# A change to a kernel

A Trainium2 kernel in raw Bass. Each change is traced through the code before it is run; then its result is given, and at the end why.

## The inputs

From the reference program:

~~~python
D_MODEL = 2048
BATCH = 1
SEQ = 256
DEPTH = 1
SSM_WIDTH = D_MODEL // 2
SSM_GROUP = 16
SSM_GROUPS = SSM_WIDTH // SSM_GROUP
SSM_STATE = 64
ATTN_WIDTH = D_MODEL - SSM_WIDTH
HEAD_DIM = 128
N_HEADS = ATTN_WIDTH // HEAD_DIM
DILATED_BRANCHES = ((128, 1), (512, 4), (2048, 16))
FFN_HIDDEN = ((8 * D_MODEL + 3 * 256 - 1) // (3 * 256)) * 256
IN_PROJ_WIDTH = SSM_WIDTH + 3 * ATTN_WIDTH
N_MOD = 6
DT_MIN = 1e-3
DT_MAX = 1e-1
NORM_EPS = 1e-6
MASK_VALUE = -1e30
GRID_W = 64
MEM_LEN = 256
EPS = 1e-6
NA_HEADS = 8
NA_HEAD_DIM = 128
NA_WIDTH = NA_HEADS * NA_HEAD_DIM
NA_ROWS_MAX = 8
NA_COLS = 16
MLA_HEADS = 8
MLA_Q_RANK = 512
MLA_KV_RANK = 256
MLA_NOPE_DIM = 128
MLA_ROPE_DIM = 64
MLA_V_DIM = 128
MLA_QK_DIM = MLA_NOPE_DIM + MLA_ROPE_DIM
MLA_WIDTH = MLA_HEADS * MLA_V_DIM
ROPE_THETA = 10000.0
Q_BLOCK = 128
D_MIX = NA_WIDTH + MLA_WIDTH
IN_WIDTH = 3 * NA_WIDTH + MLA_Q_RANK + MLA_KV_RANK + MLA_ROPE_DIM
X_HEADS = 4
X_HEAD_DIM = D_MODEL // X_HEADS
def setup_inputs(seed=0):
    out = dict(first_inputs(seed))
    for name, value in second_inputs(seed + 1).items():
        if name != "x":
            out[name + "_2"] = value
    return out
def setup_inputs(seed=0):
    import zlib
    import numpy as np
    out = dict(_drawn_inputs(seed))
    spreads = {}
    factors = {'norm1_w': 8.0,
     'ssm_a_re': 64.0,
     'ssm_a_im': 43.096,
     'ssm_log_dt': 60.272,
     'ssm_b_re': 60.352,
     'ssm_b_im': 64.0,
     'ssm_c_re': 60.232,
     'ssm_c_im': 64.0,
     'q_norm_w': 8.0,
     'k_norm_w': 8.0,
     'norm2_w': 7.186,
     'q_norm_2': 7.149,
     'kv_norm_2': 4.162,
     'na_out_norm_2': 5.143,
     'mla_out_norm_2': 5.336,
     'ln_mem_2': 8.0,
     'mem_norm_2': 8.0,
     'ln_ffn_2': 5.092,
     'final_norm_2': 8.068}
    for name, (base, spread) in spreads.items():
        noise = np.random.default_rng([zlib.crc32(name.encode()), seed]).standard_normal(out[name].shape)
        drawn = base * np.exp(spread * noise) if base else spread * noise
        out[name] = __import__('jax').numpy.asarray(drawn.astype(out[name].dtype))
    for name, factor in factors.items():
        out[name] = (out[name] * factor).astype(out[name].dtype)
    return out
~~~

## The kernel

This version passes the check below. Parts that the changes do not touch are left out, as marked.

~~~python
from contextlib import ExitStack
import concourse.bass as bass
from concourse import mybir
from concourse.alu_op_type import AluOpType as ALU
F32 = mybir.dt.float32
F32R = mybir.dt.float32r
BF16 = mybir.dt.bfloat16
ACT = mybir.ActivationFunctionType
AX = mybir.AxisListType
P = 128
D = 2048
S = 256
RT = S // P
KD = D // P
CW = 512
# ... lines 16 to 19 left out
SSM_W = 1024
GROUPS, GC, NST = 64, 16, 64
STILES = GROUPS * NST // P
HEADS, HD = 8, 128
X_HEADS, XHD = 4, 512
XKT = XHD // P
# ... lines 26 to 32 left out
NOPE, ROPE, VD = 128, 64, 128
HROPE = ROPE // 2
QK = NOPE + ROPE
# ... lines 36 to 44 left out
MAGIC = 12582912.0
# ... lines 46 to 75 left out
PAR = {n: i for i, n in enumerate(
    "dt ard mag th k r sin sh sh2 phl den rden cos nr ni t1 t2 zr zi".split())}
def build(nc, A, out):
    with ExitStack() as ctx:
# ... lines 80 to 82 left out
        def sb(name, offset, shape, dt=F32):
            count = 1
            for n in shape[1:]:
                count *= n
            assert offset + count * (2 if dt == BF16 else 4) <= size, name
            return nc.alloc_sbuf_tensor_at(name, shape, dt, offset=base + offset)
        KB = 1024
# ... lines 90 to 132 left out
        PH = 155 * KB + 512
# ... lines 134 to 146 left out
        mult = sb("mult", PH + 42 * KB, [P, RT, S])
        bt = [sb(f"bt{c}", PH + 4 * KB * c, [P, 8, P]) for c in range(2)]
        ct = [sb(f"ct{c}", PH + (8 + 4 * c) * KB, [P, 8, P]) for c in range(2)]
        bb = [sb(f"bb{c}", PH + (16 + 4 * c) * KB, [P, STILES, 2 * GC]) for c in range(2)]
        bn = [sb(f"bn{c}", PH + (24 + 2 * c) * KB, [P, STILES, GC]) for c in range(2)]
        cn = [sb(f"cn{c}", PH + (28 + 2 * c) * KB, [P, 8, NST]) for c in range(2)]
        cc = [sb(f"cc{c}", PH + (40 + 4 * c) * KB, [P, 8, P]) for c in range(2)]
# ... lines 154 to 163 stand in the diff
        SP_ = 144 * KB
# ... lines 165 to 173 stand in the diff
        gate1_b = sb("gate1_b", PH + 24 * KB, [P, D])
        act_hi = sb("act_hi", PH, [P, 16, S], F32R)
        act_lo = sb("act_lo", PH + 16 * KB, [P, 16, S], F32R)
        fg = sb("fg", PH + 32 * KB, [P, RT, CW])
        rtmp = sb("rtmp", PH + 40 * KB, [P, RT, CW])
        wide_b = sb("wide_b", PH + 44 * KB, [P, D])
        proj2 = sb("proj2", PH, [P, RT, IN2])
# ... lines 181 to 190 left out
        bank = [ctx.enter_context(nc.psum_tensor(f"bank{i}", [P, CW], F32)) for i in range(8)]
# ... lines 192 to 197 left out
        def sem(name):
            return ctx.enter_context(nc.semaphore(name))
        landed = [sem(f"landed{s}") for s in range(RING)]
        hi_done = sem("hi_done")
        lo_done = sem("lo_done")
        used = sem("used")
        acc_free = [sem(f"acc_free{p}") for p in range(2)]
        x_upd = sem("x_upd")
        gated = sem("gated")
        ada_full = sem("ada_full")
        ada_free = [sem(f"ada_free{b}") for b in range(2)]
        adast_free = [sem(f"adast_free{b}") for b in range(2)]
        kvst_free = [sem(f"kvst_free{b}") for b in range(2)]
        nt_sq = [sem("nt_sq0"), sem("nt_sq1")]
        nt_var, nt_rstd, nt_xn, nt_tp, nt_full, nt_hi, nt_out = (
            sem(n) for n in ("nt_var", "nt_rstd", "nt_xn", "nt_tp", "nt_full", "nt_hi", "nt_out"))
        tp_done, tp_out = sem("tp_done"), sem("tp_out")
        (at_t, at_qk, at_rope, at_s, at_sb, at_mx, at_m, at_e, at_pm, at_r, at_pt, at_pc, at_o, at_y) = (
            sem(n) for n in ("at_t", "at_qk", "at_rope", "at_s", "at_sb", "at_mx", "at_m", "at_e", "at_pm", "at_r",
                             "at_pt", "at_pc", "at_o", "at_y"))
        ld = {n: sem("ld_" + n) for n in (
            "x", "mem", "vec", "c", "mrow0", "mrow1", "masks", "spar", "sdt", "sb", "sc", "iota", "gate1", "gate2",
            "rpb0", "rpb1", "rpb2", "toep", "bias0", "bias1", "na_const", "xk", "xv", "final", "parity", "gstore")}
        (s_id, s_half, s_vec, s_vcol, s_csil, s_ct, s_cT, s_ccol, s_mod, s_modT, s_modc, s_qk, s_qkv, s_qkr, s_qkn,
         s_kr, s_zero, s_fin, s_out) = (
# ... lines 223 to 233 stand in the diff
            return (sa_hi[:, k, :], sa_lo[:, k, :]) if k < 8 else (s2_hi[:, k - 8, :], s2_lo[:, k - 8, :])
        def vec(name, k=0):
            return vcol[:, VAT[name] + k:VAT[name] + k + 1]
        def chunks_out(eng, q):
            eng.wait_ge(acc_free[0], 2 + 2 * ((q + 1) // 2))
            eng.wait_ge(acc_free[1], 2 + 2 * (q // 2))
        NTSRC = {
# ... lines 241 to 249 left out
        NTSCALE = {"mem": "mem_norm_2", "hmix": "ln_mix_2", "cq": "q_norm_2", "ckv": "kv_norm_2",
# ... lines 251 to 257 left out
        VSRC = {
# ... lines 259 to 262 left out
        YDST = {"dil": QKSRC["dil"][0], "na": QKSRC["na"][0], "mla": QKSRC["mla"][0],
                "cross": lambda t, h: xq[:, t, h * XHD:h * XHD + XHD]}
        block = ctx.enter_context(nc.Block())
        def bcast(ap, *dims):
            return bass.AP(ap.tensor, ap.offset, [list(ap.ap[0])] + [list(d) for d in dims])
# ... lines 268 to 283 left out
        def _(sp_):
            sp_.dma_start(mem[:, :, :], A["mem_2"].rearrange("b (t p) n -> p (b t) n", p=P)).then_inc(ld["mem"], 16)
            sp_.dma_start(crow[:, :], A["c"].rearrange("b (k p) -> (b k) p", p=P)).then_inc(ld["c"], 16)
            for name, k in VECS:
                w = A[name]
                flat = bass.AP(w.tensor, w.offset, [[P, k], [1, P]])
                sp_.dma_start(vrow[VAT[name]:VAT[name] + k, :], flat).then_inc(ld["vec"], 16)
# ... lines 291 to 294 left out
            def load(blk, j, w, k, kt, col, cols):
                u = 4 * blk + j
                sp_.wait_ge(lo_done, u + 1)
                sp_.dma_start(raw[j % RING][:, 0:kt, 0:cols], w[:, k:k + kt, bass.ds(col, cols)])\
                   .then_inc(landed[j % RING], 16)
            def load_chunk(blk, j, w, col, units=4, cols=CW, kt=UK, k0=0):
                for n in range(units):
                    load(blk, j + n, w, k0 + n * kt, kt, col, cols)
# ... lines 303 to 350 left out
            load_chunk(UNIT0["in2"] // 4 + 6, 4, w, 7 * CW, cols=IN2 - 7 * CW)
            w = kview("w_uq_2")
            for c in range(4):
                load_chunk(UNIT0["uq"] // 4, c, w, c * 2 * QK, units=1, cols=2 * QK)
# ... lines 355 to 370 left out
        def _(pool):
# ... lines 372 to 402 left out
            for n, name in enumerate(("ssm_a_re", "ssm_a_im")):
# ... lines 404 to 406 left out
            pool.dma_start(dtr[64:96, :], A["ssm_log_dt"].rearrange("d (t g) -> (d t) g", g=2)).then_inc(ld["sdt"], 16)
            for n, name in enumerate(("ssm_b_re", "ssm_b_im")):
                a = A[name]
                pool.dma_start(bn[n][:, :, :], bass.AP(a.tensor, a.offset, [[GC, P], [P * GC, STILES], [1, GC]]))\
                    .then_inc(ld["sb"], 16)
            for n, name in enumerate(("ssm_c_re", "ssm_c_im")):
                a = A[name]
# ... lines 414 to 419 stand in the diff
                .then_inc(ld["gate1"], 16)
            power(STAT0["h2"])
            pool.dma_start(wide_b[:, :], bass.AP(scr_gate.tensor, scr_gate.offset + 48 * P, [[0, P], [1, D]]))\
                .then_inc(ld["gate2"], 16)
            power(STAT0["hmix"])
            pool.wait_ge(x_upd, 2 + 2 * 16)
            pool.memset(zrow[:, :], 0.0).then_inc(s_zero, 1)
# ... lines 427 to 455 left out
            for h in range(HEADS):
# ... lines 457 to 460 left out
                pool.tensor_tensor(bias[b][:, :, :], bias[b][:, :, :], bcast(colmask[:, :], [0, RT], [1, S]), ALU.add)\
# ... lines 462 to 478 left out
        def _(pe):
            pe.sem_inc(used, RING)
            pe.sem_inc(ff_tp, 2)
            def split_ready(u):
                pe.wait_ge(lo_done, u + RING + 1)
            def chunk(blk, j, half_q, c, units=4, cols=CW, kt=UK, stat=sa, k0=0, before=()):
                pair = c % 2
                pe.wait_ge(acc_free[pair], 2 * (half_q + c // 2) + 2)
                for n in range(units):
                    s = (j + n) % RING
                    split_ready(4 * blk + j + n)
                    for kk in range(kt):
# ... lines 491 to 495 left out
                        for t in range(RT):
                            o = bank[2 * pair + t][:, 0:cols]
                            rows = slice(t * P, t * P + P)
                            pe.matmul(o, shi[:, rows], whi[s][:, kk, 0:cols], start=first, stop=False)
                            pe.matmul(o, shi[:, rows], wlo[s][:, kk, 0:cols], start=False, stop=False)
                            mm = pe.matmul(o, slo[:, rows], whi[s][:, kk, 0:cols], start=False, stop=last)
                    mm.then_inc(used, 1)
            def ada_chunk(blk, j, half_a, a):
                b = a % 2
                pe.wait_ge(ada_free[b], half_a + a // 2 + 1)
                for n in range(4):
                    s = (j + n) % RING
                    split_ready(4 * blk + j + n)
                    for kk in range(UK):
# ... lines 510 to 512 left out
                        mm = pe.matmul(bank[6 + b][:, :], two, wlo[s][:, kk, :], start=False, stop=(k == KD - 1))
                    mm.then_inc(used, 1)
            def turn_pair(name, j):
# ... lines 516 to 522 left out
                for kk in range(2):
                    for t in range(RT):
                        src = xn[n % 2][:, t, kk * P:kk * P + P] if stat else NTSRC[name](t, (2 * j + kk) * P, P)
                        mm = pe.transpose(bank[4 + n % 2][:, kk * S + t * P:kk * S + t * P + P], src, ident[:, :])
                mm.then_inc(nt_tp, 1)
# ... lines 528 to 530 left out
            def turn_on_the_way(pairs, ahead):
                def step(p):
                    for q, (name, m) in enumerate(pairs):
                        if q - ahead[q] == p or (p == 0 and q - ahead[q] < 0):
                            turn_pair(name, m)
                    name, m = pairs[p]
                    pe.wait_ge(nt_out, PAIR0[name] + m + 1)
                return {2 * p: (lambda p=p: step(p)) for p in range(len(pairs))}
            def eight(name):
                return turn_on_the_way([(name, m) for m in range(8)], [2] * 8)
            def turn_plain(src, pairs, n0):
                for j in range(pairs):
# ... lines 543 to 545 left out
                    for kk in range(2):
                        for t in range(RT):
                            mm = pe.transpose(bank[6 + n % 2][:, kk * S + t * P:kk * S + t * P + P],
                                              src(t, (2 * j + kk) * P), ident[:, :])
                    mm.then_inc(tp_done, 1)
# ... lines 551 to 591 left out
            def head_turn(kind, n):
# ... lines 593 to 601 left out
                if kind == "cross":
                    for kt in range(XKT):
                        for t in range(RT):
                            mm = pe.transpose(bank[kt // 2][:, kt % 2 * S + t * P:kt % 2 * S + t * P + P],
                                              xq[:, t, h * XHD + kt * P:h * XHD + kt * P + P], ident[:, :])
                    mm.then_inc(at_t, 1)
                    return
                for w, src in enumerate(QKSRC[kind]):
                    for t in range(RT):
                        mm = pe.transpose(bank[b][:, w * S + t * P:w * S + t * P + P], src(t, h), ident[:, :])
                if kind == "mla":
                    for t in range(RT):
                        mm = pe.transpose(bank[6 + b][0:ROPE, (2 + t) * P:(3 + t) * P],
                                          q_mla[:, t, h, NOPE:QK], ident[:, :])
                mm.then_inc(at_t, 1)
            def head_scores(kind, n):
# ... lines 618 to 623 left out
                for t in range(RT):
                    rows = slice(t * P, t * P + P)
                    o = bank[2 + b][:, t * S:t * S + S]
                    if kind == "cross":
                        for kt in range(XKT):
                            mm = pe.matmul(o, xqT[:, kt, rows], xkT[:, h * XKT + kt, :], start=(kt == 0),
                                           stop=(kt == XKT - 1))
                    else:
                        mm = pe.matmul(o, qkT[b][:, 0, rows], qkT[b][:, 1, :], start=True, stop=(kind != "mla"))
                        if kind == "mla":
                            mm = pe.matmul(o, rT[b][:, rows], krT[:, :], start=False, stop=True)
                mm.then_inc(at_s, 1)
            def head_turn_p(kind, n):
# ... lines 637 to 643 left out
                for t in range(RT):
                    for kt in range(RT):
                        mm = pe.transpose(bank[4 + b][:, kt * S + t * P:kt * S + t * P + P],
                                          sp[b][:, t, kt * P:kt * P + P], ident[:, :])
                mm.then_inc(at_pt, 1)
            def head_values(kind, n):
# ... lines 650 to 657 left out
                for t in range(RT):
                    o = bank[6 + t][:, :] if kind == "cross" else bank[6 + b][:, t * P:t * P + P]
                    for kt in range(RT):
                        mm = pe.matmul(o, pT[b][:, kt, t * P:t * P + P], VSRC[kind](kt, h), start=(kt == 0),
                                       stop=(kt == RT - 1))
                mm.then_inc(at_o, 1)
# ... lines 664 to 682 left out
            pe.wait_ge(ss_par, 1)
            pe.transpose(bank[6][:, 0:96], srow[:, :], ident[0:96, 0:96]).then_inc(ss_parT, 1)
            for m in range(8):
                src, n = (bb, m // 2) if m < 4 else (cc, (m - 4) // 2)
                pe.wait_ge(ss_bb, n + 1 if m < 4 else n + 3)
                if m >= 2:
                    pe.wait_ge(ss_btc, m - 1)
                for q in range(4):
                    k = 4 * (m % 2) + q
                    s = bb[n][:, 4 * k:4 * k + 4, :] if m < 4 else cc[n][:, k, :]
                    mm = pe.transpose(bank[4 + m % 2][:, q * P:q * P + P], s, ident[:, :])
                mm.then_inc(ss_btp, 1)
            pe.wait_ge(ss_btc, 8)
# ... lines 696 to 719 stand in the diff
                pe.wait_ge(acc_free[c], 2 * (CHUNK0["glu"] // 2) + 2)
                split_ready(UNIT0["glu"] + 2 * c + 1)
                for m in range(4):
                    o = bank[2 * c + m // 2][:, m % 2 * S:m % 2 * S + S]
                    cols = slice(m * P, m * P + P)
                    for k in range(8):
                        s, kk = 2 * c + k // UK, k % UK
                        pe.matmul(o, whi[s][:, kk, cols], sa_hi[:, k, :], start=(k == 0), stop=False)
                        pe.matmul(o, whi[s][:, kk, cols], sa_lo[:, k, :], start=False, stop=False)
                        mm = pe.matmul(o, wlo[s][:, kk, cols], sa_hi[:, k, :], start=False, stop=(k == 7))
                mm.then_inc(used, 2)
# ... lines 731 to 733 left out
            def ffn(stage, f0, norm):
                blk, hq = UNIT0[stage] // 4, CHUNK0[stage] // 2
                def turn_hidden(f, free):
                    pe.wait_ge(acc_free[1], free)
                    for hf in range(2):
                        pe.wait_ge(ff_lo, 2 * f + hf + 1)
                        for kk in range(2):
                            for t in range(RT):
                                mm = pe.transpose(bank[4 + hf][:, kk * S + t * P:kk * S + t * P + P],
                                                  fg[:, t, (2 * hf + kk) * P:(2 * hf + kk) * P + P], ident[:, :])
                        mm.then_inc(ff_tp, 1)
# ... lines 745 to 769 left out
            chunk(UNIT0["in2"] // 4 + 6, 4, CHUNK0["in2"] // 2 + 3, 1, cols=IN2 - 7 * CW)
# ... lines 771 to 773 left out
            for c in range(4):
                chunk(UNIT0["uq"] // 4, c, CHUNK0["uq"] // 2, c, units=1, cols=2 * QK)
# ... lines 776 to 781 left out
            for t in range(RT):
                mm = pe.transpose(bank[7][0:ROPE, (2 + t) * P:(3 + t) * P], kr[:, t, :], ident[:, :])
            mm.then_inc(s_krt, 1)
# ... lines 785 to 798 left out
        def _(act):
            for b in range(2):
                act.sem_inc(ada_free[b], 1)
                act.sem_inc(adast_free[b], 16)
                act.sem_inc(kvst_free[b], 16)
            def pump(blk, j):
# ... lines 805 to 810 left out
                act.activation(whi[s][:, :, :], raw[s][:, :, :], ACT.Copy).then_inc(hi_done, 1)
# ... lines 812 to 816 left out
            def norm_turn(name):
# ... lines 818 to 822 left out
                for j in range(k_tiles // 2):
# ... lines 824 to 827 left out
                    if name in ("yatt", "ocross"):
                        act.activation(full[b][:, :, :], bank[4 + b][:, :].rearrange("p (k s) -> p k s", k=2), ACT.Copy)\
                            .then_inc(nt_full, 1)
                        continue
                    for kk in range(2):
                        k = 2 * j + kk
                        o, i = full[b][:, kk, :], bank[4 + b][:, kk * S:kk * S + S]
                        if name in ("h1", "h2"):
                            m, shift = (0, 0) if name == "h1" else (1, 48)
                            ins = act.activation(o, i, ACT.Identity, scale=scol[m][:, k:k + 1],
                                                 bias=modc[:, shift + k:shift + k + 1])
                        else:
                            ins = act.activation(o, i, ACT.Copy, scale=vec(NTSCALE[name], k))
                    ins.then_inc(nt_full, 1)
# ... lines 842 to 852 left out
            def copy_out(blk, j, c, dst, cols=CW):
                unit_used(blk, j)
                act.activation(dst, bank[2 * (c % 2)][:, 0:cols], ACT.Copy).then_inc(acc_free[c % 2], 1)
# ... lines 856 to 860 left out
            def ada_out(blk, j, half_a, a, col):
# ... lines 862 to 864 left out
                act.activation(adast[b][:, :], bank[6 + b][0:2, :], ACT.Copy).then_inc(ada_free[b], 1)
# ... lines 866 to 897 left out
            def turn_plain(pairs, n0, dst):
                for j in range(pairs):
                    n = n0 + j
                    act.wait_ge(tp_done, n + 1)
                    act.activation(dst[:, 2 * j:2 * j + 2, :], bank[6 + n % 2][:, :].rearrange("p (k s) -> p k s", k=2),
                                   ACT.Copy).then_inc(tp_out, 1)
            turn_plain(4, 0, uT)
            def head_in(kind, n):
                b = n % 2
                act.wait_ge(at_t, n + 1)
                if kind == "cross":
                    act.wait_ge(at_s, n)
                    act.activation(xqT[:, 0:2, :], bank[0][:, :].rearrange("p (k s) -> p k s", k=2), ACT.Copy)
                    act.activation(xqT[:, 2:4, :], bank[1][:, :].rearrange("p (k s) -> p k s", k=2), ACT.Copy)\
# ... lines 912 to 915 left out
                if kind == "dil":
                    act.activation(qkT[b][:, 0, :], bank[b][:, 0:S], ACT.Copy, scale=qscol[:, :])
                    act.activation(qkT[b][:, 1, :], bank[b][:, S:2 * S], ACT.Copy).then_inc(at_qk, 1)
                else:
                    act.activation(qkT[b][:, :, :], bank[b][:, :].rearrange("p (k s) -> p k s", k=2), ACT.Copy)\
                        .then_inc(at_qk, 1)
            def head_exp(kind, n):
# ... lines 923 to 927 left out
                for t in range(RT):
                    src = sp[b][:, t, :] if kind in ("dil", "na") else bank[2 + b][:, t * S:t * S + S]
                    scale = {"mla": QK ** -0.5, "cross": XHD ** -0.5}.get(kind, 1.0)
                    acc = {} if kind == "dil" else dict(accum_out=rsum[:, b, t:t + 1])
                    ins = act.activation(sp[b][:, t, :], src, ACT.Exp, bias=negm[:, b, t:t + 1], scale=scale, **acc)
                ins.then_inc(at_e, 1)
            def head_out(kind, n):
# ... lines 935 to 937 left out
                for t in range(RT):
                    o = bank[6 + t][:, :] if kind == "cross" else bank[6 + b][:, t * P:t * P + P]
                    ins = act.activation(YDST[kind](t, h), o, ACT.Copy, scale=rden[:, b, t:t + 1])
                ins.then_inc(at_y, 1)
# ... lines 942 to 957 left out
            def p_(name):
                return par[:, PAR[name], :]
            act.wait_ge(ss_pc, 1)
            act.activation(p_("dt"), scolp[:, 64:96], ACT.Exp).then_inc(ss_exp, 1)
            act.wait_ge(ss_trig, 1)
            act.activation(p_("mag"), p_("ard"), ACT.Exp).then_inc(ss_exp, 1)
            act.wait_ge(ss_trig, 2)
            act.activation(p_("sin"), p_("r"), ACT.Sin)
            act.activation(p_("sh"), p_("r"), ACT.Sin, scale=0.5).then_inc(ss_exp, 1)
            act.wait_ge(ss_exp, 3)
            act.activation(p_("sh2"), p_("sh"), ACT.Square).then_inc(ss_exp, 1)
            for m in range(8):
                act.wait_ge(ss_btp, m + 1)
                dst = (bt if m < 4 else ct)[(m % 4) // 2]
                act.activation(dst[:, 4 * (m % 2):4 * (m % 2) + 4, :],
# ... lines 973 to 987 stand in the diff
                pumps(blk, 2 * c, 2)
                act.wait_ge(used, RING + 4 * blk + 2 * c + 2)
                for m in range(2):
                    act.activation(sig[:, 4 * c + 2 * m:4 * c + 2 * m + 2, :],
                                   bank[2 * c + m][:, :].rearrange("p (k s) -> p k s", k=2), ACT.Sigmoid)\
                        .then_inc(acc_free[c], 1)
# ... lines 994 to 1000 left out
            def hidden_heads(f, k):
                for hf in range(2):
                    act.wait_ge(ff_tp, 2 * f + hf + 3)
                    act.activation(act_hi[:, bass.ds(k + 2 * hf, 2), :],
                                   bank[4 + hf][:, :].rearrange("p (k s) -> p k s", k=2), ACT.Copy).then_inc(ff_hi, 1)
# ... lines 1006 to 1031 left out
            for c in range(2):
                cols = (CW, IN2 - 7 * CW)[c]
                pumps(blk, 4 * c, 4)
                copy_out(blk, 4 * c + 3, c, proj2[:, 0, (6 + c) * CW:(6 + c) * CW + cols], cols)
# ... lines 1036 to 1063 left out
        def _(dve):
            dve.sem_inc(lo_done, RING)
            dve.sem_inc(x_upd, 2)
            dve.sem_inc(ff_lo, 2)
            for p in range(2):
                dve.sem_inc(acc_free[p], 2)
            linked = [0]
            def link(ins):
                linked[0] += 1
                ins.then_inc(link_dve, 1)
                dve.wait_ge(link_dve, linked[0])
            def pump(blk, j):
# ... lines 1076 to 1081 left out
                dve.tensor_tensor(wlo[s][:, :, :], raw[s][:, :, :], whi[s][:, :, :].bitcast(F32), ALU.subtract)\
# ... lines 1083 to 1088 left out
            def stats(name, s, p0, width):
# ... lines 1090 to 1098 left out
                dve.tensor_tensor_reduce(o, src, src, 1.0, 0.0, ALU.mult, ALU.add, ss[:, 1:2]).then_inc(nt_sq[1], 1)
# ... lines 1100 to 1103 left out
                dve.tensor_scalar(var[:, :], ss[:, :], 1.0 / width, EPS, ALU.mult, ALU.add).then_inc(nt_var, 1)
                dve.wait_ge(nt_rstd, s + 1)
            def norm_turn(name, units_used):
# ... lines 1107 to 1110 left out
                def normed(j):
# ... lines 1112 to 1114 left out
                    for t in range(RT):
# ... lines 1116 to 1118 left out
                        ins = dve.tensor_scalar(o, src, rstd[:, t:t + 1], None, ALU.mult)
                    ins.then_inc(nt_xn, 1)
# ... lines 1121 to 1127 left out
                for j in range(pairs):
# ... lines 1129 to 1136 left out
                    dve.tensor_tensor(lo[:, k:k + 2, :], full[b][:, :, :], hi[:, k:k + 2, :].bitcast(F32), ALU.subtract)\
                        .then_inc(nt_out, 1)
            def copy_out(blk, j, c, dst, cols=CW):
                unit_used(blk, j)
                dve.tensor_copy(dst, bank[2 * (c % 2) + 1][:, 0:cols]).then_inc(acc_free[c % 2], 1)
            def add_out(blk, j, hq, c, col):
                unit_used(blk, j)
                dve.wait_ge(acc_free[c % 2], 2 * (hq + c // 2) + 2)
                for t in range(RT):
                    xs = x[:, t, bass.ds(col, CW)]
                    dve.tensor_tensor(xs, bank[2 * (c % 2) + t][:, :], xs, ALU.add).then_inc(acc_free[c % 2], 1)
            def gated_out(blk, j, hq, c, col, gate, g):
# ... lines 1149 to 1153 left out
                for t in range(RT):
                    dve.wait_ge(acc_free[c % 2], 2 * (hq + c // 2) + 3 + t)
                    xs = x[:, t, bass.ds(col, CW)]
                    dve.tensor_tensor(xs, rtmp[:, t, :], xs, ALU.add).then_inc(x_upd, 1)
# ... lines 1158 to 1166 left out
            dve.tensor_tensor(pairs_[:, :, 1], cT[:, :], pairs_[:, :, 0].bitcast(F32), ALU.subtract).then_inc(s_ccol, 1)
# ... lines 1168 to 1184 left out
            def modulation(m, rows):
                dve.wait_ge(ld[f"mrow{m}"], 32)
                link(dve.tensor_tensor(mrow[m][0:rows, 0, :], mrow[m][0:rows, 0, :], mrow[m][0:rows, 1, :], ALU.add))
                dve.tensor_tensor(mrow[m][0:rows, 0, :], mrow[m][0:rows, 0, :], mbias[m][0:rows, :], ALU.add)\
# ... lines 1189 to 1192 left out
                link(dve.tensor_scalar(scol[m][:, :], modc[:, at_:at_ + KD], 1.0, None, ALU.add))
# ... lines 1194 to 1209 left out
            for t in range(RT):
                for half_ in range(2):
                    cols = slice(SSM_W * (1 + half_), SSM_W * (2 + half_))
                    link(dve.tensor_tensor(sqs[:, :], proj[:, t, cols], proj[:, t, cols], ALU.mult))
                    link(dve.tensor_reduce(qk_ss[:, t, 8 * half_:8 * half_ + 8],
                                           sqs[:, :].rearrange("p (h e) -> p h e", e=HD), AX.X, ALU.add))
            dve.tensor_scalar(qk_ss[:, :, :], qk_ss[:, :, :], 1.0 / HD, EPS, ALU.mult, ALU.add).then_inc(s_qkv, 1)
            dve.wait_ge(s_qkr, 1)
            for t in range(RT):
                qk = proj[:, t, SSM_W:3 * SSM_W].rearrange("p (h e) -> p h e", e=HD)
                ins = dve.tensor_tensor(qk, qk, bcast(qk_rs[:, t, :], [1, 2 * HEADS], [0, HD]), ALU.mult)
            ins.then_inc(s_qkn, 1)
            dve.wait_ge(ld["masks"], 32)
            def head_max(kind, n):
# ... lines 1224 to 1229 left out
                flat = sp[b][:, :, :].rearrange("p t s -> p (t s)")
                if kind == "dil":
                    dve.scalar_tensor_tensor(out=flat, in0=dist[:, :, :].rearrange("p t s -> p (t s)"),
                                             scalar=-(2.0 ** -(h + 1)), in1=scores, op0=ALU.mult, op1=ALU.add)\
                        .then_inc(at_sb, 1)
                    dve.wait_ge(at_sb, n + 1)
                    scores = flat
                elif kind == "na":
                    dve.wait_ge(s_kb, h + 1)
                    dve.scalar_tensor_tensor(out=flat, in0=scores, scalar=HD ** -0.5,
                                             in1=bias[b][:, :, :].rearrange("p t s -> p (t s)"), op0=ALU.mult, op1=ALU.add)\
                        .then_inc(at_sb, 1)
                    dve.wait_ge(at_sb, n + 1)
                    scores = flat
# ... lines 1244 to 1246 left out
                scale = {"mla": QK ** -0.5, "cross": XHD ** -0.5}.get(kind, 1.0)
                dve.tensor_scalar(negm[:, b, :], mx[:, b, :], -scale, None, ALU.mult).then_inc(at_m, 1)
            def head_sum(kind, n):
                b = n % 2
                dve.wait_ge(at_e, n + 1)
                if kind == "dil":
                    for t in range(RT):
                        ins = dve.scalar_tensor_tensor(out=sp[b][:, t, :], in0=sp[b][:, t, :], scalar=1.0,
                                                       in1=mult[:, t, :], op0=ALU.mult, op1=ALU.mult,
                                                       accum_out=rsum[:, b, t:t + 1])
                    ins.then_inc(at_pm, 1)
# ... lines 1258 to 1286 left out
            def p_(name):
                return par[:, PAR[name], :]
# ... lines 1289 to 1292 left out
            dve.tensor_copy(srow[64:96, :].rearrange("p (g n) -> p g n", n=NST), bcast(dtr[64:96, :], [1, 2], [0, NST]))\
                .then_inc(ss_par, 1)
            dve.wait_ge(ss_parT, 1)
            dve.tensor_copy(scolp[:, :], bank[6][:, 0:96]).then_inc(ss_pc, 1)
            dve.wait_ge(ss_exp, 1)
            link(dve.tensor_tensor(p_("ard"), are, p_("dt"), ALU.mult))
            dve.tensor_tensor(p_("th"), aim, p_("dt"), ALU.mult).then_inc(ss_trig, 1)
            dve.wait_ge(ss_trig, 1)
            link(dve.tensor_scalar(p_("k"), p_("th"), 1.0 / TWO_PI, MAGIC, ALU.mult, ALU.add))
            link(dve.tensor_scalar(p_("k"), p_("k"), MAGIC, None, ALU.subtract))
            link(dve.scalar_tensor_tensor(out=p_("r"), in0=p_("k"), scalar=-PI_HEAD, in1=p_("th"), op0=ALU.mult, op1=ALU.add))
            link(dve.scalar_tensor_tensor(out=p_("r"), in0=p_("k"), scalar=-PI_REST, in1=p_("r"), op0=ALU.mult, op1=ALU.add))
            dve.tensor_scalar(p_("r"), p_("r"), 3.1415925, -3.1415925, ALU.min, ALU.max).then_inc(ss_trig, 1)
            dve.wait_ge(ss_trig, 2)
            link(dve.tensor_scalar(phh[:, :], p_("r"), 1.0 / TWO_PI, None, ALU.mult))
            head = phh[:, :].bitcast(F32)
            link(dve.scalar_tensor_tensor(out=p_("phl"), in0=head, scalar=-PI_HEAD, in1=p_("r"), op0=ALU.mult, op1=ALU.add))
            link(dve.scalar_tensor_tensor(out=p_("phl"), in0=head, scalar=-PI_REST, in1=p_("phl"), op0=ALU.mult, op1=ALU.add))
            link(dve.tensor_scalar(p_("phl"), p_("phl"), 1.0 / TWO_PI, None, ALU.mult))
            link(dve.tensor_tensor(p_("den"), are, are, ALU.mult))
            link(dve.tensor_tensor(p_("t1"), aim, aim, ALU.mult))
            link(dve.tensor_tensor(p_("den"), p_("den"), p_("t1"), ALU.add))
            link(dve.reciprocal(p_("rden"), p_("den")))
            dve.wait_ge(ss_exp, 4)
            link(dve.tensor_scalar(p_("cos"), p_("sh2"), -2.0, 1.0, ALU.mult, ALU.add))
            link(dve.tensor_tensor(p_("nr"), p_("mag"), p_("cos"), ALU.mult))
            link(dve.tensor_tensor(p_("ni"), p_("mag"), p_("sin"), ALU.mult))
            link(dve.tensor_scalar(p_("nr"), p_("nr"), 1.0, None, ALU.subtract))
            link(dve.tensor_tensor(p_("t1"), p_("nr"), are, ALU.mult))
            link(dve.tensor_tensor(p_("t2"), p_("ni"), aim, ALU.mult))
            link(dve.tensor_tensor(p_("t1"), p_("t1"), p_("t2"), ALU.add))
            link(dve.tensor_tensor(p_("zr"), p_("t1"), p_("rden"), ALU.mult))
            link(dve.tensor_tensor(p_("t1"), p_("ni"), are, ALU.mult))
            link(dve.tensor_tensor(p_("t2"), p_("nr"), aim, ALU.mult))
            link(dve.tensor_tensor(p_("t1"), p_("t1"), p_("t2"), ALU.subtract))
            link(dve.tensor_tensor(p_("zi"), p_("t1"), p_("rden"), ALU.mult))
# ... lines 1329 to 1331 left out
            z3 = {c: bcast(p_(c), [1, STILES], [0, GC]) for c in ("zr", "zi")}
            for m, (b_, z) in enumerate(((0, "zr"), (1, "zi"), (1, "zr"), (0, "zi"))):
                link(dve.tensor_tensor(btmp[:, m], bn[b_][:, :, :], z3[z], ALU.mult))
            for c in range(2):
                for g in range(2):
                    rows, cols = slice(64 * g, 64 * g + 64), slice(GC * g, GC * g + GC)
                    ins = dve.tensor_tensor(bb[c][rows, :, cols], btmp[rows, 2 * c], btmp[rows, 2 * c + 1],
                                            (ALU.subtract, ALU.add)[c])
                ins.then_inc(ss_bb, 1)
            dve.wait_ge(ss_bb, 2)
            dve.wait_ge(ld["parity"], 16)
            dve.wait_ge(ld["sc"], 32)
            for c in range(2):
                for g in range(2):
                    ins = dve.tensor_scalar(cc[c][:, :, NST * g:NST * g + NST], cn[c][:, :, :], parity[:, g:g + 1],
                                            (1.0, -1.0)[c], ALU.mult, ALU.mult)
# ... lines 1348 to 1416 stand in the diff
                pumps(blk, 2 * c, 2)
            for c in range(2):
                kt = slice(4 * c, 4 * c + 4)
                g4 = rtmp[:, :, :].rearrange("p t (k s) -> p (t k) s", s=S)
                link(dve.tensor_tensor(g4, sa_hi[:, kt, :].bitcast(F32), sa_lo[:, kt, :].bitcast(F32), ALU.add))
                dve.wait_ge(acc_free[c], 2 * (CHUNK0["glu"] // 2) + 4)
                link(dve.tensor_tensor(sig[:, kt, :], sig[:, kt, :], g4, ALU.mult))
                link(dve.tensor_copy(y2_hi[:, kt, :], sig[:, kt, :]))
                dve.tensor_tensor(y2_lo[:, kt, :], sig[:, kt, :], y2_hi[:, kt, :].bitcast(F32), ALU.subtract)\
# ... lines 1426 to 1438 left out
            def hidden_rests(f, k):
                for hf in range(2):
                    dve.wait_ge(ff_hi, 2 * f + hf + 1)
                    ks = bass.ds(k + 2 * hf, 2)
                    dve.tensor_tensor(act_lo[:, ks, :], bank[4 + hf][:, :].rearrange("p (k s) -> p k s", k=2),
                                      act_hi[:, ks, :].bitcast(F32), ALU.subtract).then_inc(ff_lo, 1)
            def ffn(stage, f0, residual):
                blk, hq = UNIT0[stage] // 4, CHUNK0[stage] // 2
                for third, (c0, n) in enumerate(THIRDS):
# ... lines 1448 to 1475 left out
            for c in range(2):
                cols = (CW, IN2 - 7 * CW)[c]
                pumps(blk, 4 * c, 4)
                copy_out(blk, 4 * c + 3, c, proj2[:, 1, (6 + c) * CW:(6 + c) * CW + cols], cols)
# ... lines 1480 to 1488 left out
            def rope(rows, o1, o2, x1, x2, dims):
                cs, sn = (bcast(a[:, :, :], *dims) for a in (ropec, ropes))
                a, b_, c_, d_ = rows
                dve.tensor_tensor(a, x1, cs, ALU.mult)
                dve.tensor_tensor(b_, x2, sn, ALU.mult)
                dve.tensor_tensor(c_, x1, sn, ALU.mult)
                link(dve.tensor_tensor(d_, x2, cs, ALU.mult))
                dve.tensor_tensor(o1, a, b_, ALU.subtract)
                link(dve.tensor_tensor(o2, c_, d_, ALU.add))
# ... lines 1498 to 1506 left out
            dve.sem_inc(s_kr, 1)
# ... lines 1508 to 1540 left out
def shape_constants():
# ... lines 1542 to 1551 left out
    tables = {"dist": dist, "mult": count, "colmask": np.tile(np.where(window, 0.0, -1e30), (2, NA_ROWS)),
              "cos": np.cos(ang), "sin": np.sin(ang), "iota": np.tile(np.arange(S), (P, 1)),
# ... lines 1554 to 1567 left out
~~~

## The check

Each version is built for the chip and then run in the instruction-level simulator with its race detector on. The run must end, and the outputs must be finite and agree with the reference within bounds. A version can fail by a data race, a semaphore race, a deadlock, NaN or inf, wrong values, a read of memory that it has not written, or a refusal by the build. The simulator fills memory that was never written with NaN and refuses most reads of bytes that still belong to an earlier tile.

## Change 1, to the kernel above

~~~diff
--- before.py
+++ after.py
@@ -154,10 +154,10 @@
         btmp = sb("btmp", PH + 40 * KB, [P, 4, STILES, GC])
         turn = sb("turn", PH + 16 * KB, [P, 4, S])
         half = sb("half", PH + 20 * KB, [P, 4, S])
-        co = sb("co", PH + 24 * KB, [P, 4, S])
-        si = sb("si", PH + 28 * KB, [P, 4, S])
-        prod = sb("prod", PH + 40 * KB, [P, 4, S])
-        rot = sb("rot", PH + 44 * KB, [P, 4, S])
+        co = [sb("co0", PH + 24 * KB, [P, 4, S]), sb("co1", 8 * KB * 7, [P, 4, S])]
+        si = [sb("si0", PH + 28 * KB, [P, 4, S]), sb("si1", 8 * KB * 7 + 4 * KB, [P, 4, S])]
+        prod = [sb(f"prod{b}", 8 * KB * 11 + 4 * KB * b, [P, 4, S]) for b in range(2)]
+        rot = [sb(f"rot{b}", PH + (40 + 4 * b) * KB, [P, 4, S]) for b in range(2)]
         iota = sb("iota", PH + 48 * KB, [P, S])
         yt = sb("yt", PH + 49 * KB, [P, S])
         gt = sb("gt", PH + 50 * KB, [P, S])
@@ -165,9 +165,9 @@
         srow = sb("srow", SP_, [96, P])
         dtr = sb("dtr", SP_ + 512, [96, 2])
         scolp = sb("scolp", SP_ + 1024, [P, 96])
-        NPAR = 24
-        par = sb("par", SP_ + 2 * KB, [P, NPAR, STILES])
-        phh = sb("phh", SP_ + 6 * KB, [P, STILES], F32R)
+        par = sb("par", SP_ + 3 * 512, [P, len(PAR), STILES])
+        phh = sb("phh", SP_ + 4 * KB - 128, [P, STILES], F32R)
+        phase = sb("phase", SP_ + 4 * KB, [P, 2, STILES, 16])
         y2_hi = sb("y2_hi", PH, [P, 8, S], F32R)
         y2_lo = sb("y2_lo", PH + 8 * KB, [P, 8, S], F32R)
         sig = sb("sig", PH + 16 * KB, [P, 8, S])
@@ -223,11 +223,11 @@
             sem(n) for n in ("s_id", "s_half", "s_vec", "s_vcol", "s_csil", "s_ct", "s_cT", "s_ccol", "s_mod", "s_modT",
                              "s_modc", "s_qk", "s_qkv", "s_qkr", "s_qkn", "s_kr", "s_zero", "s_fin", "s_out"))
         link_dve = sem("link_dve")
-        (ss_par, ss_parT, ss_pc, ss_exp, ss_bb, ss_btp, ss_btc, ss_ang, ss_sin, ss_tab, ss_bu, ss_rot, ss_scan,
-         ss_prod, ss_y, ss_yt, ss_gt, ss_g, ss_trig, ss_gs) = (
-            sem(n) for n in ("ss_par", "ss_parT", "ss_pc", "ss_exp", "ss_bb", "ss_btp", "ss_btc", "ss_ang", "ss_sin",
-                             "ss_tab", "ss_bu", "ss_rot", "ss_scan", "ss_prod", "ss_y", "ss_yt", "ss_gt", "ss_g",
-                             "ss_trig", "ss_gs"))
+        (ss_par, ss_parT, ss_pc, ss_exp, ss_bb, ss_btp, ss_btc, ss_phase, ss_add, ss_ang, ss_sin, ss_tab, ss_bu,
+         ss_pp, ss_y, ss_yt, ss_gt, ss_g, ss_trig) = (
+            sem(n) for n in ("ss_par", "ss_parT", "ss_pc", "ss_exp", "ss_bb", "ss_btp", "ss_btc", "ss_phase",
+                             "ss_add", "ss_ang", "ss_sin", "ss_tab", "ss_bu", "ss_pp", "ss_y", "ss_yt", "ss_gt", "ss_g",
+                             "ss_trig"))
         ss_d, s_kb, s_krt, s_krT, gl_y2 = (sem(n) for n in ("ss_d", "s_kb", "s_krt", "s_krT", "gl_y2"))
         ff_tp, ff_hi, ff_lo = (sem(n) for n in ("ff_tp", "ff_hi", "ff_lo"))
         def sa(k):
@@ -414,6 +414,32 @@
                 pool.dma_start(cn[n][:, :, :], bass.AP(a.tensor, a.offset, [[NST, P], [P * NST, 8], [1, NST]]))\
                     .then_inc(ld["sc"], 16)
             pool.dma_start(iota[:, :], A["const_iota"]).then_inc(ld["iota"], 16)
+            def add_angles(k):
+                if k:
+                    pool.wait_ge(ss_sin, 2 * k)
+                j = slice(4 * k, 4 * k + 4)
+                pool.tensor_tensor(turn[:, :, :].rearrange("p q (a b) -> p q a b", b=16),
+                                   bcast(phase[:, 0, j, :], [16, 4], [1, 16], [0, 16]),
+                                   bcast(phase[:, 1, j, :], [16, 4], [0, 16], [1, 16]), ALU.add).then_inc(ss_add, 1)
+            def turn_forward(j):
+                k, q, b = j // 4, j % 4, j % 2
+                c_, s_ = co[k % 2][:, q, :], si[k % 2][:, q, :]
+                pool.wait_ge(ss_tab, k + 1)
+                if j >= 2:
+                    pool.wait_ge(ss_y, j - 1)
+                pool.wait_ge(ss_d, 8 * j + 7)
+                pool.tensor_tensor(prod[b][:, 0, :], rot[b][:, 1, :], c_, ALU.mult).then_inc(ss_pp, 1)
+                pool.tensor_tensor(prod[b][:, 2, :], rot[b][:, 1, :], s_, ALU.mult).then_inc(ss_pp, 1)
+                pool.wait_ge(ss_d, 8 * j + 8)
+                pool.scalar_tensor_tensor(out=prod[b][:, 1, :], in0=rot[b][:, 3, :], scalar=-1.0, in1=s_, op0=ALU.mult,
+                                          op1=ALU.mult).then_inc(ss_pp, 1)
+                pool.tensor_tensor(prod[b][:, 3, :], rot[b][:, 3, :], c_, ALU.mult).then_inc(ss_pp, 1)
+            pool.wait_ge(ss_phase, 1)
+            add_angles(0)
+            for j in range(STILES):
+                if j % 4 == 0 and j + 4 < STILES:
+                    add_angles(j // 4 + 1)
+                turn_forward(j)
             pool.wait_ge(ld["gstore"], 16)
             pool.wait_ge(ss_g, 8)
             pool.dma_start(gate1_b[:, :], bass.AP(scr_gate.tensor, scr_gate.offset, [[0, P], [1, D]]))\
@@ -696,24 +722,25 @@
             def drive(j):
                 k, q = j // 4, j % 4
                 if j >= 4:
-                    pe.wait_ge(ss_d, 12 * (j - 4) + 4)
+                    pe.wait_ge(ss_d, 8 * (j - 4) + 4)
                 rows = slice(32 * q, 32 * q + 32)
                 for c in range(2):
                     mm = pe.matmul(bank[q][:, c * S:c * S + S], bt[c][rows, k, :], uT[rows, k, :], start=True, stop=True)
                 mm.then_inc(ss_bu, 1)
             def readout(j):
                 k, q = j // 4, j % 4
-                pe.wait_ge(ss_d, 12 * j + 12)
+                pe.wait_ge(ss_pp, 4 * j + 4)
                 if k >= 2 and q == 0:
                     pe.wait_ge(ss_yt, k - 1)
                 o = bank[4 + k % 2][32 * q:32 * q + 32, 0:S]
                 for m in range(4):
-                    mm = pe.matmul(o, ct[m // 2][:, k, 32 * q:32 * q + 32], prod[:, m, :], start=(m == 0), stop=(m == 3))
+                    mm = pe.matmul(o, ct[m // 2][:, k, 32 * q:32 * q + 32], prod[j % 2][:, m, :], start=(m == 0), stop=(m == 3))
                 mm.then_inc(ss_y, 1)
-            drive(0)
+            for j in range(3):
+                drive(j)
             for j in range(STILES):
-                if j + 1 < STILES:
-                    drive(j + 1)
+                if j + 3 < STILES:
+                    drive(j + 3)
                 readout(j)
             pe.wait_ge(ss_g, 8)
             for c in range(2):
@@ -973,15 +1000,21 @@
                                bank[4 + m % 2][:, :].rearrange("p (k s) -> p k s", k=4), ACT.Copy).then_inc(ss_btc, 1)
             def sines(k):
                 act.wait_ge(ss_ang, k + 1)
+                if k >= 2:
+                    act.wait_ge(ss_pp, 16 * (k - 1))
+                act.activation(si[k % 2][:, :, :], turn[:, :, :], ACT.Sin, scale=6.283185)
                 if k:
-                    act.wait_ge(ss_d, 48 * k)
-                act.activation(si[:, :, :], turn[:, :, :], ACT.Sin, scale=6.283185)
+                    act.wait_ge(ss_tab, k)
                 act.activation(half[:, :, :], turn[:, :, :], ACT.Sin, scale=3.1415925).then_inc(ss_sin, 1)
                 act.wait_ge(ss_sin, 2 * k + 1)
                 act.activation(half[:, :, :], half[:, :, :], ACT.Square).then_inc(ss_sin, 1)
+            sines(0)
             for k in range(8):
-                sines(k)
+                if k + 1 < 8:
+                    sines(k + 1)
                 act.wait_ge(ss_yt, k + 1)
+                if k:
+                    act.wait_ge(ss_g, k)
                 act.activation(gt[:, :], yt[:, :], ACT.Gelu_apprx_tanh).then_inc(ss_gt, 1)
             blk = UNIT0["glu"] // 4
             for c in range(2):
@@ -1348,69 +1381,80 @@
                 ins.then_inc(ss_bb, 1)
             dve.wait_ge(ld["iota"], 16)
             dve.wait_ge(ss_btp, 8)
+            whole = half[:, :, :].rearrange("p q s -> p (q s)").rearrange("p (w j a) -> p w j a", w=2, a=16)
+            flat = [[0, STILES], [16, 16]], [[0, STILES], [1, 16]]
+            for w in range(2):
+                ins = dve.tensor_tensor(phase[:, w], bcast(head, [1, STILES], [0, 16]), bcast(iota[:, :], *flat[w]), ALU.mult)
+            link(ins)
+            link(dve.tensor_scalar(whole, phase[:, :, :, :], MAGIC, MAGIC, ALU.add, ALU.subtract))
+            link(dve.tensor_tensor(phase[:, :, :, :], phase[:, :, :, :], whole, ALU.subtract))
+            for w in range(2):
+                ins = dve.tensor_tensor(whole[:, w], bcast(p_("phl"), [1, STILES], [0, 16]), bcast(iota[:, :], *flat[w]),
+                                        ALU.mult)
+            link(ins)
+            link(dve.tensor_tensor(phase[:, :, :, :], phase[:, :, :, :], whole, ALU.add))
+            link(dve.tensor_scalar(whole, phase[:, :, :, :], MAGIC, MAGIC, ALU.add, ALU.subtract))
+            link(dve.tensor_tensor(phase[:, :, :, :], phase[:, :, :, :], whole, ALU.subtract))
+            dve.sem_inc(ss_phase, 1)
             def angles(k):
-                if k:
-                    dve.wait_ge(ss_sin, 2 * k)
-                for q in range(4):
-                    j = 4 * k + q
-                    ins = dve.tensor_scalar(turn[:, q, :], iota[:, :], head[:, j:j + 1], None, ALU.mult)
-                link(ins)
-                link(dve.tensor_scalar(half[:, :, :], turn[:, :, :], MAGIC, MAGIC, ALU.add, ALU.subtract))
-                link(dve.tensor_tensor(turn[:, :, :], turn[:, :, :], half[:, :, :], ALU.subtract))
-                for q in range(4):
-                    j = 4 * k + q
-                    ins = dve.scalar_tensor_tensor(out=turn[:, q, :], in0=iota[:, :], scalar=p_("phl")[:, j:j + 1],
-                                                   in1=turn[:, q, :], op0=ALU.mult, op1=ALU.add)
-                link(ins)
+                dve.wait_ge(ss_add, k + 1)
                 link(dve.tensor_scalar(half[:, :, :], turn[:, :, :], MAGIC, MAGIC, ALU.add, ALU.subtract))
                 dve.tensor_tensor(turn[:, :, :], turn[:, :, :], half[:, :, :], ALU.subtract).then_inc(ss_ang, 1)
+            def cosines(k):
                 dve.wait_ge(ss_sin, 2 * k + 2)
-                dve.tensor_scalar(co[:, :, :], half[:, :, :], -2.0, 1.0, ALU.mult, ALU.add).then_inc(ss_tab, 1)
-                dve.wait_ge(ss_tab, k + 1)
+                if k >= 2:
+                    dve.wait_ge(ss_pp, 16 * (k - 1))
+                dve.tensor_scalar(co[k % 2][:, :, :], half[:, :, :], -2.0, 1.0, ALU.mult, ALU.add).then_inc(ss_tab, 1)
             def scan_tile(j):
-                q = j % 4
-                c_, s_ = co[:, q, :], si[:, q, :]
+                q, b, n = j % 4, j % 2, 8 * j
+                c_, s_ = co[j // 4 % 2][:, q, :], si[j // 4 % 2][:, q, :]
                 br, bi = bank[q][:, 0:S], bank[q][:, S:2 * S]
                 mag = par[:, PAR["mag"], j:j + 1].broadcast_to([P, S])
-                n = 12 * j
                 def step(ins):
                     ins.then_inc(ss_d, 1)
+                dve.wait_ge(ss_tab, j // 4 + 1)
                 dve.wait_ge(ss_bu, j + 1)
-                if j:
-                    dve.wait_ge(ss_d, n)
-                step(dve.tensor_tensor(rot[:, 0, :], br, c_, ALU.mult))
-                step(dve.tensor_tensor(rot[:, 1, :], bi, s_, ALU.mult))
-                step(dve.tensor_tensor(rot[:, 2, :], bi, c_, ALU.mult))
-                step(dve.tensor_tensor(rot[:, 3, :], br, s_, ALU.mult))
+                if j >= 2:
+                    dve.wait_ge(ss_pp, 4 * (j - 1))
+                step(dve.tensor_tensor(rot[b][:, 0, :], br, c_, ALU.mult))
+                step(dve.tensor_tensor(rot[b][:, 1, :], bi, s_, ALU.mult))
+                step(dve.tensor_tensor(rot[b][:, 2, :], bi, c_, ALU.mult))
+                step(dve.tensor_tensor(rot[b][:, 3, :], br, s_, ALU.mult))
                 dve.wait_ge(ss_d, n + 2)
-                step(dve.tensor_tensor(rot[:, 0, :], rot[:, 0, :], rot[:, 1, :], ALU.add))
+                step(dve.tensor_tensor(rot[b][:, 0, :], rot[b][:, 0, :], rot[b][:, 1, :], ALU.add))
                 dve.wait_ge(ss_d, n + 4)
-                step(dve.tensor_tensor(rot[:, 2, :], rot[:, 2, :], rot[:, 3, :], ALU.subtract))
+                step(dve.tensor_tensor(rot[b][:, 2, :], rot[b][:, 2, :], rot[b][:, 3, :], ALU.subtract))
                 dve.wait_ge(ss_d, n + 5)
-                step(dve.tensor_tensor_scan(rot[:, 1, :], mag, rot[:, 0, :], 0.0, ALU.mult, ALU.add))
+                step(dve.tensor_tensor_scan(rot[b][:, 1, :], mag, rot[b][:, 0, :], 0.0, ALU.mult, ALU.add))
                 dve.wait_ge(ss_d, n + 6)
-                step(dve.tensor_tensor_scan(rot[:, 3, :], mag, rot[:, 2, :], 0.0, ALU.mult, ALU.add))
-                if j:
-                    dve.wait_ge(ss_y, j)
-                dve.wait_ge(ss_d, n + 7)
-                step(dve.tensor_tensor(prod[:, 0, :], rot[:, 1, :], c_, ALU.mult))
-                step(dve.tensor_tensor(prod[:, 2, :], rot[:, 1, :], s_, ALU.mult))
-                dve.wait_ge(ss_d, n + 8)
-                step(dve.scalar_tensor_tensor(out=prod[:, 1, :], in0=rot[:, 3, :], scalar=-1.0, in1=s_, op0=ALU.mult,
-                                              op1=ALU.mult))
-                step(dve.tensor_tensor(prod[:, 3, :], rot[:, 3, :], c_, ALU.mult))
-            for k in range(8):
-                angles(k)
-                for q in range(4):
-                    scan_tile(4 * k + q)
+                step(dve.tensor_tensor_scan(rot[b][:, 3, :], mag, rot[b][:, 2, :], 0.0, ALU.mult, ALU.add))
+            def output(k):
                 dve.wait_ge(ss_y, 4 * k + 4)
                 if k:
                     dve.wait_ge(ss_gt, k)
                 dve.scalar_tensor_tensor(out=yt[:, :], in0=uT[:, k, :], scalar=vec("ssm_d", k), in1=bank[4 + k % 2][:, 0:S],
                                          op0=ALU.mult, op1=ALU.add).then_inc(ss_yt, 1)
+            def split_output(k):
                 dve.wait_ge(ss_gt, k + 1)
                 link(dve.tensor_copy(sa_hi[:, k, :], gt[:, :]))
                 dve.tensor_tensor(sa_lo[:, k, :], gt[:, :], sa_hi[:, k, :].bitcast(F32), ALU.subtract).then_inc(ss_g, 1)
+            angles(0)
+            cosines(0)
+            for k in range(8):
+                scan_tile(4 * k)
+                if k + 1 < 8:
+                    angles(k + 1)
+                scan_tile(4 * k + 1)
+                if k:
+                    output(k - 1)
+                scan_tile(4 * k + 2)
+                if k + 1 < 8:
+                    cosines(k + 1)
+                scan_tile(4 * k + 3)
+                if k:
+                    split_output(k - 1)
+            output(7)
+            split_output(7)
             blk = UNIT0["glu"] // 4
             dve.wait_ge(ss_g, 8)
             for c in range(2):
~~~

### Trace

1. Hunks in order.
 - Allocation: `co`, `si`, `prod`, `rot` become pairs. co0/si0 sit at PH+24/28 KB, co1/si1 at 56/60 KB, prod at 88/92 KB, rot at PH+40/44 KB.
 - Parameters: `par` moves to SP_+1536, `phh` to SP_+3968, and `phase` is new at SP_+4096.
 - Semaphores: `ss_phase`, `ss_add`, `ss_pp` come; `ss_rot`, `ss_scan`, `ss_prod`, `ss_gs` go.
 - Pool gains `add_angles` and `turn_forward`.
 - PE: `drive` runs three tiles ahead, and `readout` waits on `ss_pp`.
 - ACT: `sines` runs one block ahead.
 - DVE: phase tables, `angles`, `cosines`, an eight-step `scan_tile`, and `output`/`split_output` one block late.

2. Parameter bytes. scolp ends at 1024+384=1408, below 1536. `PAR` has 19 names, so `par` takes 19*32*4=2432 and ends at 3968, exactly where `phh` starts; 128 bytes more reach 4096. `phase` is 2*32*16*4=4096 and ends at SP_+8192, which is 152 KB, below PH at 155.5 KB. Neighbours in the lines left out cannot be read; DVE writes `phase` only after `ss_btp` 8, when the attention work ahead of it is over.

3. Do the 56 KB and 88 KB addresses hold live weights? One unit is [P,4,512] fp32, or 8 KB, so these are the eighth and twelfth 8 KB blocks. The ring's allocation lines are left out. With raw, whi, wlo of four slots each they are whi[3] and wlo[3]. For the next writers, ACT's GLU `pumps` follow gelu(7), which waits `ss_yt` 8. That needs `output(7)`, hence `ss_y` 32, readout(31) and `ss_pp` 128, so every read of co1, si1 and prod is over. DVE's GLU pumps come after `ss_g` 8, beyond the same chain. Earlier PE weight reads precede the transposes counted by `ss_btp`, and the Trainium skill's TensorE page has matmuls complete in program order; DVE waits `ss_btp` 8 before `ss_phase`. Prefetch into raw would matter only if a raw slot lay there, which no printed line shows.

4. PH overlays. turn/half cover bb (16 to 24 KB), whose PE readers are closed by `dve.wait_ge(ss_btp, 8)` before `whole` is written and before `ss_phase` releases Pool. co0/si0 cover bn and cn, read by DVE before that point. rot0/rot1 cover btmp and cc (40 to 48 KB): cc is read by the counted transposes, and btmp by DVE work before `ss_bb`. iota at 48 KB stays clear.

5. Phase arithmetic. `whole` has 2*32*16=1024 elements, equal to half. `flat[0]` reads iota[0,16,..,240], `flat[1]` reads 0..15. In `add_angles`, `[16, 4], [1, 16], [0, 16]` on w=0 plus `[16, 4], [0, 16], [1, 16]` on w=1 puts phase(16a)+phase(b) at position 16a+b, the right time index. Each term lies in half a turn, the sum within one turn, and `angles` rounds again, so the Sin argument stays within 3.1415925. Head times a small integer, then the low part, each reduced, keeps the precision. All dependent steps are linked; `dve.sem_inc(ss_phase, 1)` follows the last link's wait.

6. Does Pool touch anything illegal? Its operands are turn, phase, prod, rot, co, si, all SBUF. `scalar_tensor_tensor` with an immediate -1.0 moves from DVE to Pool; the Trainium skill does not list it for that engine, nor forbid it. No Pool instruction reads another Pool output, so the core-to-core hazard on the GPSIMD page has nothing to act on.

7. turn and half. `add_angles(1)` waits `ss_sin` 2, which means block 0's Square is complete and both Sin reads of turn precede it on ACT. `angles(k)` waits `ss_add` k+1. For half, `angles(k+1)` follows scan_tile(4k), which waited `ss_tab` k+1, so cosines(k) has read half. ACT's half write waits `ss_ang` k+1 and `ss_tab` k; cosines waits `ss_sin` 2k+2. For k=7: `ss_ang` 8, `ss_tab` 7, `ss_sin` 16. All closed.

8. co/si reuse. Block k=2 writes co[0] and si[0] after `ss_pp` 16, the end of Pool's tiles 0..3. Tile 3's last Pool product waited `ss_d` 32, so DVE's own table reads are over too. At k=7 the count is 96, tiles 0..23, and block 5 ends at tile 23.

9. rot and prod. scan_tile(2) waits `ss_pp` 4, which is tile 0; scan_tile(31) waits 120, tiles 0..29. turn_forward(2) waits `ss_y` 1, readout(0); turn_forward(31) waits 30, readout(29). Pool reads rot 1 after 8j+7 and rot 3 after 8j+8, matching the seventh and eighth steps. The dropped `ss_d` n wait at tile start covered the single rot; the other parity buffer now makes it unneeded. Could a wait be met by the wrong increment? `ss_d` is raised by DVE alone and `ss_pp` by Pool alone, each in queue order, so no alternative increment exists.

10. PSUM. drive(4) waits `ss_d` 4, the four bank reads of tile 0; drive(31) waits 8*27+4=220. Early drives 0..3 enter banks 0..3 after PE has waited the `ss_bb` counts and `ss_btc` 8, beyond earlier DVE and ACT reads. output(k-1) reads bank 4+(k-1)%2 while PE fills the other; readout(8) waits `ss_yt` 1, output(0). Different q use different quadrants, so each start flag clears only its own.

11. Cycle check, middle block k=3. scan_tile(12) needs `ss_tab` 4 (cosines(3), issued in block 2) and drive(12), which precedes readout(9). angles(4) needs add_angles(4), which needs sines(3), already finished. output(2) needs readout(11), which needs drive(14), `ss_d` 84, passed. cosines(4) needs sines(4); ACT issues it after gelu(2), which needs output(2) just done and `ss_g` 2 from block 2. split_output(2) needs gelu(2). At the ends, cosines(0) needs only sines(0), and output(7) needs `ss_gt` 7. No cycle.

12. yt and gt: output(k) waits `ss_gt` k; gelu(k) waits `ss_yt` k+1 and, for k≥1, `ss_g` k, so split_output has read gt. gate1's DMA over co0/si0 waits `ss_g` 8, beyond the last product.

13. Semaphores: both 19-name lists agree in order, four out and three in. PE's `ss_pp` wait replaces 12*j+12, and none of the printed lines keeps an old count.

14. Weighing: no fault appears on the printed lines. The riskiest access is the borrowing of 56 KB and 88 KB, closed by `pe.wait_ge(ss_pp, 4 * j + 4)` feeding `ss_y`, `ss_yt`, `ss_g` ahead of the GLU pumps. What stays open is the layout left out and Pool's scalar instruction. The forecast is a pass.

Verdict before the run: it passes the check (chance of passing: 80 in 100).

### Result

The version was refused by the build.

~~~text
ValueError: I-1891: Engine Pool is invalid for TensorScalarPtr instruction. Must be DVE. A scalar_tensor_tensor runs only on the Vector engine (DVE), and the compiler refuses the program. Use nc.vector.scalar_tensor_tensor
  line 1609, in kernel: build(nc, {n.removeprefix("in_"): a for n, a in aps.items()}, out)
  line 370, in build: @block.gpsimd
  line 442, in _: turn_forward(j)
  line 434, in turn_forward: pool.scalar_tensor_tensor(out=prod[b][:, 1, :], in0=rot[b][:, 3, :], scalar=-1.0, in1=s_, op0=ALU.mult,
~~~

## Trying a fix

The message refuses `pool.scalar_tensor_tensor` in `turn_forward`, called at line 442 and failing at line 434: its TensorScalarPtr instruction is valid only on DVE. The change set this off by moving the four products from DVE to Pool with the opcode unchanged; step 6 left the opcode open. The only purpose of the -1.0 is the minus before rot[3]*s_. Swapping signs in `co`, `si` or rot[3] cannot supply it, since each flips two of four products sharing two `ct` tables. A repair needs the difference from `tensor_tensor`: Pool multiplies rot[3] by s_, then subtracts that from product 0, and `readout` omits slot 1. The subtraction reads Pool's own products, so it needs a wait, and its increment makes `ss_pp` five per tile. No other Pool `scalar_tensor_tensor` is printed.

~~~diff
--- before.py
+++ after.py
@@ -432,7 +432,8 @@
                 pool.tensor_tensor(prod[b][:, 2, :], rot[b][:, 1, :], s_, ALU.mult).then_inc(ss_pp, 1)
                 pool.wait_ge(ss_d, 8 * j + 8)
-                pool.scalar_tensor_tensor(out=prod[b][:, 1, :], in0=rot[b][:, 3, :], scalar=-1.0, in1=s_, op0=ALU.mult,
-                                          op1=ALU.mult).then_inc(ss_pp, 1)
+                pool.tensor_tensor(prod[b][:, 1, :], rot[b][:, 3, :], s_, ALU.mult).then_inc(ss_pp, 1)
                 pool.tensor_tensor(prod[b][:, 3, :], rot[b][:, 3, :], c_, ALU.mult).then_inc(ss_pp, 1)
+                pool.wait_ge(ss_pp, 5 * j + 3)
+                pool.tensor_tensor(prod[b][:, 0, :], prod[b][:, 0, :], prod[b][:, 1, :], ALU.subtract).then_inc(ss_pp, 1)
             pool.wait_ge(ss_phase, 1)
             add_angles(0)
@@ -730,9 +731,9 @@
             def readout(j):
                 k, q = j // 4, j % 4
-                pe.wait_ge(ss_pp, 4 * j + 4)
+                pe.wait_ge(ss_pp, 5 * j + 5)
                 if k >= 2 and q == 0:
                     pe.wait_ge(ss_yt, k - 1)
                 o = bank[4 + k % 2][32 * q:32 * q + 32, 0:S]
-                for m in range(4):
+                for m in (0, 2, 3):
                     mm = pe.matmul(o, ct[m // 2][:, k, 32 * q:32 * q + 32], prod[j % 2][:, m, :], start=(m == 0), stop=(m == 3))
                 mm.then_inc(ss_y, 1)
@@ -1002,5 +1003,5 @@
                 act.wait_ge(ss_ang, k + 1)
                 if k >= 2:
-                    act.wait_ge(ss_pp, 16 * (k - 1))
+                    act.wait_ge(ss_pp, 20 * (k - 1))
                 act.activation(si[k % 2][:, :, :], turn[:, :, :], ACT.Sin, scale=6.283185)
                 if k:
@@ -1404,5 +1405,5 @@
                 dve.wait_ge(ss_sin, 2 * k + 2)
                 if k >= 2:
-                    dve.wait_ge(ss_pp, 16 * (k - 1))
+                    dve.wait_ge(ss_pp, 20 * (k - 1))
                 dve.tensor_scalar(co[k % 2][:, :, :], half[:, :, :], -2.0, 1.0, ALU.mult, ALU.add).then_inc(ss_tab, 1)
             def scan_tile(j):
@@ -1416,5 +1417,5 @@
                 dve.wait_ge(ss_bu, j + 1)
                 if j >= 2:
-                    dve.wait_ge(ss_pp, 4 * (j - 1))
+                    dve.wait_ge(ss_pp, 5 * (j - 1))
                 step(dve.tensor_tensor(rot[b][:, 0, :], br, c_, ALU.mult))
                 step(dve.tensor_tensor(rot[b][:, 1, :], bi, s_, ALU.mult))
~~~

Pool now issues only `tensor_tensor` in `turn_forward`, a form it already uses. The wait at 5*j+3 covers products 0, 2 and 1 before the subtraction, and every `ss_pp` wait counts five per tile, 160 in all. The three matmuls keep `start` at m=0 and `stop` at m=3. The new risks are a missed count and the Pool dependency; the larger one is that the build refusal hid a layout clash around 56 KB, 88 KB or `phase`, whose neighbours are not printed. Chance of passing: 77 in 100.

The patched version passed the check.

The pass confirms that the refused opcode was the fault and that no other fault was hidden behind it in this check. The patch cures it for the check: Pool still makes the products, the subtraction supplies the minus, and `ss_pp` is recounted at its four old waits. It gives up PE's fourth readout matmul for a fifth Pool instruction. The try's "A repair needs the difference from `tensor_tensor`" is too strong: leaving that one product on DVE, where it stood before the change, with the counts to match, was another way, which was not tried. The new wait at `5 * j + 3` was not tested alone, and the patched version was not run on a chip.

## Why change 1 failed

The deciding rule is the build's, and its source is the message: `scalar_tensor_tensor` belongs to DVE alone, and an immediate scalar does not make it legal on Pool. Before the change the same expression was `dve.scalar_tensor_tensor(out=prod[:, 1, :], ...)`; being on DVE is what protected it.

On a chip. The build refuses this version, so no program exists and nothing reaches a chip.

The trace in hindsight. Step 6 is where it went wrong. It named the right instruction, "`scalar_tensor_tensor` with an immediate -1.0 moves from DVE to Pool", then went on without settling whether Pool may issue it. Step 14 left the instruction open yet still forecast a pass, and its "no fault appears on the printed lines" is false: the refused line stands in the diff.

The printed code gave a warning: every other printed `scalar_tensor_tensor` is issued as `dve.`, while the Pool compute calls printed outside this line are `tensor_tensor`, `memset` and the helper `power`, whose body is left out. A new pairing of engine and instruction, found on no other printed line, was enough to put a refusal by the build first, though not to give the refusal's exact rule.

Step 13 holds: the new tuple and its list of strings have 19 names each, in the same order, and 20 old names less four plus three make 19. The refusal itself tested none of the ordering steps. In the patched version step 6's remark that no Pool instruction reads another Pool output no longer applies: the subtraction reads Pool's own products, each core on its own partitions.

To carry over. When a change moves an instruction from DVE to another engine, check that very instruction for that engine before any ordering: `scalar_tensor_tensor` runs on DVE alone, even with an immediate scalar, while the plain `tensor_tensor` products, add and subtraction used here also build on Pool.
